# A change to a kernel

A Trainium2 kernel in raw Bass. Each change is traced through the code before it is run; then its result is given, and at the end why.

## The inputs

From the reference program:

~~~python
D_MODEL = 1024
BATCH = 1
SEQ = 256
DEPTH = 2
DEC_BATCH = 8
DEC_SEQ = 1
PAST_LEN = 2048
PAGE_SIZE = 128
N_A = DEPTH // 2
N_B = DEPTH - N_A
PLE_DIM = 256
CONV_W = 31
N_HEADS = 16
QK_NOPE = 64
QK_ROPE = 32
V_HEAD = 64
Q_LORA = 384
KV_LORA = 256
ROPE_THETA = 10000.0
SCALE = 1.0 / math.sqrt(QK_NOPE + QK_ROPE)
N_GROUPS = 4
EXPERTS_PER_GROUP = 8
N_EXPERTS = N_GROUPS * EXPERTS_PER_GROUP
TOP_K = 2
EXPERT_FF = 512
MOE_BLOCK = 128
Q_BLOCK = 128
EPS = 1e-6
kernel_name = 'yoco_conformer_mla_hmoe_step'
~~~

The reference program's inputs, by name, type and shape:

~~~text
x_prompt: float32 [1, 256, 1024]
x_sample: float32 [8, 1, 1024]
cache_conv: float32 [1, 8, 30, 1024]
cache_latent: float32 [160, 128, 256]
cache_kpe: float32 [160, 128, 32]
page_table: int32 [8, 16]
p_prompt: float32 [2, 1, 256, 256]
p_sample: float32 [2, 8, 1, 256]
g_mix: float32 [2, 1024]
g_ffn: float32 [2, 1024]
g_ple: float32 [2, 1024]
g_final: float32 [1024]
conv_w_in: float32 [1, 1024, 2048]
conv_b_in: float32 [1, 2048]
conv_w_dw: float32 [1, 31, 1024]
conv_b_dw: float32 [1, 1024]
conv_ln_g: float32 [1, 1024]
conv_ln_b: float32 [1, 1024]
conv_w_out: float32 [1, 1024, 1024]
conv_b_out: float32 [1, 1024]
g_kv_in: float32 [1024]
w_dkv: float32 [1024, 256]
g_kv_lat: float32 [256]
w_kr: float32 [1024, 32]
w_uk: float32 [256, 16, 64]
w_uv: float32 [256, 16, 64]
w_dq: float32 [1, 1024, 384]
g_q_lat: float32 [1, 384]
w_uq: float32 [1, 384, 1536]
w_o: float32 [1, 1024, 1024]
w_group: float32 [2, 1024, 4]
b_group: float32 [2, 4]
w_inner: float32 [2, 1024, 4, 8]
b_inner: float32 [2, 4, 8]
w_exp_gate: float32 [2, 32, 1024, 512]
w_exp_up: float32 [2, 32, 1024, 512]
w_exp_down: float32 [2, 32, 512, 1024]
w_ple_gate: float32 [2, 1024, 1024]
b_ple_gate: float32 [2, 1024]
w_ple_proj: float32 [2, 256, 1024]
~~~

## The kernel

This version passes the check below. Parts that the changes do not touch are left out, as marked.

~~~python
from contextlib import ExitStack
import concourse.bass as bass
from concourse import mybir
import numpy as np
F32 = mybir.dt.float32
BF16 = mybir.dt.bfloat16
I32 = mybir.dt.int32
U32 = mybir.dt.uint32
ALU = mybir.AluOpType
ACT = mybir.ActivationFunctionType
AX = mybir.AxisListType
P = 128
D = 1024
DC = D // P
SEQ = 256
NB = 8
T = SEQ + NB
TILES = [(0, P), (P, P), (SEQ, NB)]
PAST = 2048
PAGE = 128
PAGES = PAST // PAGE
CW = 31
CTX = CW - 1
H = 16
NOPE, ROPE, VH = 64, 32, 64
QL, KL = 384, 256
QC, KC = QL // P, KL // P
SCALE = float(1.0 / np.sqrt(NOPE + ROPE))
# ... lines 29 to 39 left out
PER = P // SLOT
# ... lines 41 to 47 left out
J = PAST // P
CACHE = J * (KL + ROPE)
UP = 2 * DC * FF
# ... lines 51 to 53 left out
SHIFT = SEQ + PER * (STEPS - 1)
# ... lines 55 to 67 left out
def constants():
    c = np.zeros((P, NCONST), np.float32)
    def put(name, rows, value):
        a, n = CONST[name]
        c[rows, a:a + n] = value
    i = np.arange(P)
    put("ident", slice(None), np.eye(P))
    put("before", slice(None), i[:, None] < i[None, :])
    diagonal = np.where(i[None, :] <= i[:, None], 0.0, NEG)
    put("mask", slice(None), np.concatenate([diagonal, np.zeros((P, P)), diagonal], axis=1))
    pos = np.concatenate([np.arange(SEQ), np.full(NB, PAST)]).astype(np.float32)
    half = ROPE // 2
# ... lines 80 to 82 left out
    both = np.concatenate([cos, cos, -sin, sin], axis=0)
    put("rope", slice(0, 64), both)
    put("rope", slice(64, 128), both)
    put("iota", slice(None), np.arange(WIDE)[None, :])
    put("steps", slice(None), SLOT * np.arange(1, 9)[None, :])
    put("valid", slice(None), np.stack([i < n for _, n in TILES], axis=1))
    put("heads", slice(None), (i[:, None] % 32) == np.arange(H)[None, :])
    put("own", slice(0, NB), (i[None, :] // H) == np.arange(NB)[:, None])
    put("sub", slice(None), (i % 8)[:, None])
    put("slot_of", slice(None), P * np.arange(E // PER)[None, :] + i[:, None])
    put("group_at", slice(None), WIDE * np.arange(GROUPS + 3)[None, :] - P)
    put("over_of", slice(None), SLOT * E + P * np.arange(MAX_OVER // PER)[None, :] + i[:, None])
    put("fold", slice(None), (i % SLOT)[:, None] == np.arange(SLOT)[None, :])
# ... lines 96 to 100 left out
        self.sem = ctx.enter_context(nc.semaphore(name))
        self.base = 0
    def at(self, n):
        return self.base + n
    def ended(self, n):
        self.base += n
def setup_state(nc, ctx):
    s = Names()
    def sb(name, shape, dt=F32):
        return ctx.enter_context(nc.sbuf_tensor(name, shape, dt))
    def sem(name, layer):
        return ctx.enter_context(nc.semaphore(f"{name}{layer}"))
# ... lines 113 to 116 left out
    s.uT = sb("uT", [P, DC, T])
# ... lines 118 to 125 left out
    s.ps = ctx.enter_context(nc.psum_tensor("ps", [P, 8, 512], F32))
# ... lines 127 to 134 left out
    s.sums = Count(ctx, nc, "sums")
# ... lines 136 to 183 left out
    s.second = Count(ctx, nc, "second")
# ... lines 185 to 207 left out
    for layer in range(2):
# ... lines 209 to 218 left out
        s.over_sems.append(ov)
# ... lines 220 to 223 left out
def col(s, name, rows=slice(None)):
    a, n = CONST[name]
    return s.const[rows, a:a + n]
# ... lines 227 to 234 left out
def turn(pe, s, g, pieces, banks=4):
    if g >= banks:
        sem = (s.turned_out_dve, s.turned_out_act)[g % 2]
        pe.wait_ge(sem.sem, (g - banks) // 2 + 1)
    for src, at in pieces:
# ... lines 240 to 242 left out
        last = pe.transpose(s.ps[0:m, 8 - banks + g % banks, at:at + n], src, col(s, "ident", slice(0, n))[:, 0:n])
    last.then_inc(s.turned.sem, 1)
def turned_copy(nc, engine, s, g, copies, banks=4, on_act=None):
    on_act = g % 2 == 1 if on_act is None else on_act
    engine.wait_ge(s.turned.sem, g + 1)
    bank = s.ps[:, 8 - banks + g % banks, :]
# ... lines 249 to 272 left out
def cols_of(m, n, at=0):
    return lambda bank: bank[0:m, at:at + n]
# ... lines 275 to 277 left out
def setup_stage(nc, s, io):
    with ExitStack() as ctx:
        rows = ctx.enter_context(nc.sbuf_tensor("vec_rows", [P, 2, P], F32))
# ... lines 281 to 284 left out
        for c in range(DC):
            groups.append(([(xin[0:n, i, c * P:(c + 1) * P], t0) for i, (t0, n) in enumerate(TILES)],
                           [(s.hT[:, c, :], cols_of(P, T))]))
        groups.append(([(rows[:, 0, :], 0), (rows[0:NVEC - P, 1, :], P)], [(s.vec[:], cols_of(P, NVEC))]))
        for half in range(2):
            groups.append(([(taps[:, (4 * half + c) * P:(4 * half + c + 1) * P], c * CW) for c in range(4)],
                           [(s.taps[:, 4 * half:4 * half + 4, :].rearrange("p c k -> p (c k)"),
                             cols_of(P, 4 * CW))]))
        with nc.Block() as block:
# ... lines 294 to 302 left out
            def _(act):
                def load(dst, src):
                    act.dma_start(dst, src).then_inc(s.small_in.sem, 16)
                load(rows[:, 0, :], io["vectors"][0:P])
                load(rows[0:NVEC - P, 1, :], io["vectors"][P:NVEC])
# ... lines 308 to 372 left out
    n.squares_on_act, n.squares_on_dve, n.sums, n.root_on_act, n.apply = \
# ... lines 374 to 377 left out
def conv_stage(nc, s, io, ctxT):
    with ExitStack() as ctx:
        def sb(name, shape):
            return ctx.enter_context(nc.sbuf_tensor(name, shape, F32))
# ... lines 382 to 398 left out
        odd = sb("odd", [P, 2, SEQ])
        moved = late[:, :].rearrange("p (q c k) -> p q c k", q=PER, c=DC)
        part = sb("sample_part", [P, DC, NB])
        norm = rms_norm(nc, s, s.hT, s.uT, VEC["g_mix"], sq)
# ... lines 403 to 406 left out
        for c in range(DC):
            groups.append(([(ctx_rows[:, i, c * P:(c + 1) * P], 120 * i) for i in range(2)],
                           [(ctxT[:, c, :], cols_of(P, NB * CTX))]))
        for i in range(2):
            for k in range(PLE // P):
                groups.append(([(pin[0:n, i, j, k * P:(k + 1) * P], t0) for j, (t0, n) in enumerate(TILES)],
                               [(s.pT[:, i, k, :], cols_of(P, T))]))
        s.groups += len(groups)
        with nc.Block() as block:
            @block.sync
            def _(sp):
# ... lines 418 to 423 left out
                for i in range(2):
                    early.append((pin[:, i, 0:2, :], io["p_prompt"][i, 0].rearrange("(i p) d -> p i d", p=P)))
                    early.append((pin[0:NB, i, 2, :], io["p_sample"][i].rearrange("b s d -> (b s) d")))
# ... lines 427 to 446 left out
            def _(pe):
                norm.sums(pe)
                for m in range(DC):
# ... lines 450 to 452 left out
                    for half in range(2):
                        a = half * D + m * P
                        for k in range(DC):
                            if m == 0 and half == 0:
                                pe.wait_ge(s.normed.sem, norm.ready(k))
                            last = pe.matmul(s.ps[:, 2 * (m % 2) + half, 0:T], w_in[:, k, a:a + P], s.uT[:, k, :],
# ... lines 459 to 466 left out
                for i in range(len(pe_chunks)):
# ... lines 468 to 471 left out
                    for j in range(STEPS):
                        for q in range(PER):
                            last = pe.matmul(s.ps[SLOT * q:SLOT * (q + 1), 4 + i, 0:SEQ], diag[:, i % 2, q, j, :],
                                             copies_of[:, i % 2, q, PER * j:PER * j + SEQ],
# ... lines 476 to 478 left out
            def _(act):
# ... lines 480 to 506 left out
                for i, c in enumerate(pe_chunks):
                    act.wait_ge(s.conv_tap.sem, s.conv_tap.at(i + 1))
                    b = VEC["b_dw"] + c
                    nc.scalar.activation(acc[:, c, 0:SEQ], s.ps[:, 4 + i, 0:SEQ], ACT.Identity, bias=s.vec[:, b:b + 1])
# ... lines 511 to 519 left out
            def _(dve):
# ... lines 521 to 547 left out
                for j, c in enumerate(dve_chunks):
                    dve.wait_ge(s.conv_z.sem, s.conv_z.at(c + 1))
                    b = VEC["b_dw"] + c
                    even = acc[:, c, 0:SEQ]
                    for k in range(CW):
                        w, out = s.taps[:, c, k:k + 1], (even, odd[:, j % 2, :])[k % 2]
                        if k == 0:
                            tap = V.tensor_scalar(out, z[:, c, 0:SEQ], w, s.vec[:, b:b + 1], ALU.mult, ALU.add)
                        elif k == 1:
                            if j >= 2:
                                dve.wait_ge(s.conv_acc.sem, s.conv_acc.at((j - 1) * (CW + 1)))
                            tap = V.tensor_scalar(out, z[:, c, k:k + SEQ], w, None, ALU.mult)
                        else:
                            dve.wait_ge(s.conv_acc.sem, s.conv_acc.at(n - 1))
                            tap = V.scalar_tensor_tensor(out=out, in0=z[:, c, k:k + SEQ], scalar=w, in1=out,
# ... lines 563 to 573 left out
                link(V.tensor_reduce(part[:], ctx4, AX.X, ALU.add))
# ... lines 575 to 583 left out
                new = acc[:, :, SEQ:T]
                link(V.tensor_tensor(new, z[:, :, CTX + SEQ:CTX + T],
                                     s.taps[:, :, CTX:CW].broadcast_to([P, DC, NB]), ALU.mult))
                link(V.tensor_tensor(new, new, part[:], ALU.add))
# ... lines 588 to 596 left out
        for half in range(2):
            four = range(4 * half, 4 * half + 4)
            groups.append(([(z[:, c, SEQ:SEQ + CTX], (c % 4) * P) for c in four],
                           [(tail[:, 512 * half:512 * half + 512], cols_of(CTX, 512))]))
            groups.append(([(z[:, c, CTX + SEQ:CTX + T], (c % 4) * P) for c in four],
                           [(last_rows[:, 512 * half:512 * half + 512], cols_of(NB, 512))]))
# ... lines 603 to 621 left out
        def silu(act):
# ... lines 623 to 627 left out
            for c in range(DC):
                act.wait_ge(s.gated.sem, s.gated.at(DC + c + 1))
                b = VEC["ln_b"] + c
                nc.scalar.activation(s.uT[:, c, :], acc[:, c, :], ACT.Silu, bias=s.vec[:, b:b + 1])\
# ... lines 632 to 647 left out
        project_residual(nc, s, w_out, s.uT, DC, bias=VEC["b_out"], before=mean_and_squares,
# ... lines 649 to 715 left out
def expert_up(pe, s, up, xT, bank, ready=None):
# ... lines 717 to 730 left out
def route_stage(nc, s, io, layer, m):
    with ExitStack() as ctx:
        def sb(name, shape, dt=F32):
            return ctx.enter_context(nc.sbuf_tensor(f"{name}{layer}", shape, dt))
        rows = m.u_rows
        later, owner = sb("later", [1, MAX_OVER, E]), sb("owner", [1, MAX_OVER])
        squares = rows[:, :, :].rearrange("p i d -> p (i d)")[:, 0:DC * T].rearrange("p (c t) -> p c t", c=DC)
# ... lines 738 to 760 left out
        b, blk, row = sb("b", [P, 2, 3]), sb("blk", [P, 2, 3]), m.row
        norm = rms_norm(nc, s, s.hT, s.uT, VEC["g_ffn"] + DC * layer, squares)
        g0 = s.groups
        groups = []
        for i, (t0, n) in enumerate(TILES):
            for half in range(2):
                dst = rows[0:n, i, :].rearrange("t (c p) -> t c p", c=DC)[:, :, 64 * half:64 * half + 64]
                groups.append(([(s.uT[:, c, t0:t0 + n], (c % 4) * P) for c in range(4 * half, 4 * half + 4)],
                               [(dst, lambda bank, n=n: bank[0:n, :].rearrange("t (p c) -> t c p", c=DC))]))
        def busy(pe, n):
            for k in range(n):
                pe.matmul(s.ps[:, 3, 0:T], s.ones[:], s.uT[:, k % DC, :], start=True, stop=True)
        with nc.Block() as block:
# ... lines 774 to 777 left out
            def _(pe):
                norm.sums(pe)
                for k in range(DC):
                    pe.wait_ge(s.normed.sem, norm.ready(k))
                    last = pe.matmul(s.ps[0:G + E, 2, 0:T], s.router[:, layer, k, :], s.uT[:, k, :],
# ... lines 783 to 786 left out
                for i, (t0, n) in enumerate(TILES):
                    last = pe.transpose(s.ps[0:n, 0, 64 * i:64 * i + G + E], logitsT[:, t0:t0 + n],
                                        col(s, "ident", slice(0, G + E))[:, 0:G + E])
# ... lines 790 to 829 left out
            def _(dve):
# ... lines 831 to 834 left out
                V.tensor_copy(counting[:, 1, :], col(s, "before"))
# ... lines 836 to 935 left out
                link(V.tensor_tensor(later[:], col(s, "iota", slice(0, 1))[:, 0:MAX_OVER]
# ... lines 937 to 949 left out
def select(nc, s, sel, rel, at, first=0):
# ... lines 951 to 953 left out
        last = nc.vector.tensor_scalar(sel[:, i, :], slots, rel[:, bass.ds(at + i, 1)], None, ALU.is_equal)
    yield last
    for i in range(3):
        last = nc.vector.scalar_tensor_tensor(out=sel[:, i, :], in0=slots, scalar=rel[:, bass.ds(at + 3 + i, 1)],
                                              in1=sel[:, i, :], op0=ALU.is_equal, op1=ALU.add)
    yield last
def weigh(nc, m, rows, parts, slot_of):
    for k in range(TOPK):
        last = nc.vector.scalar_tensor_tensor(out=parts[0:rows, k, :], in0=m.wide[0:rows, 1, k, :], scalar=slot_of,
                                              in1=m.wide[0:rows, 0, k, :], op0=ALU.is_equal, op1=ALU.mult)
    yield last
    yield nc.vector.tensor_tensor(parts[0:rows, 0, :], parts[0:rows, 0, :], parts[0:rows, 1, :], ALU.add)
# ... lines 966 to 969 left out
def dispatched(pe, s, m, f, bank, at=0):
    for c in (2 * f, 2 * f + 1):
        for t, (_, rows) in enumerate(TILES):
            last = pe.matmul(s.ps[:, bank, (c % 2) * WIDE + at:(c % 2 + 1) * WIDE], rows_of(m, t, c),
                             m.sel[0:rows, t, at:WIDE], start=(t == 0), stop=(t == 2))
    return last
def dispatch_copy(copy, s, xT, f, bank, at=0):
    return copy(xT[:, 2 * f:2 * f + 2, at:WIDE],
                s.ps[:, bank, :].rearrange("p (c t) -> p c t", c=2)[:, :, at:WIDE])
def first_inputs(s):
    return s.uT[:, :, :].rearrange("p c t -> p (c t)")[:, 0:DC * WIDE].rearrange("p (c t) -> p c t", c=DC)
def experts_stage(nc, s, io, layer, m):
    with ExitStack() as ctx:
        def sb(name, shape):
            return ctx.enter_context(nc.sbuf_tensor(f"{name}{layer}", shape, F32))
# ... lines 985 to 1011 left out
        def blocks_of(engine, n, block, quad_begins=None, quad_ends=None, after=None):
# ... lines 1013 to 1029 left out
        with nc.Block() as block:
# ... lines 1031 to 1074 left out
            def _(pe):
# ... lines 1076 to 1090 left out
                def widen(n):
# ... lines 1092 to 1094 left out
                    for k in range(TOPK):
                        for i, (t0, rows) in enumerate(TILES):
                            last = pe.matmul(s.ps[:, 6 + k, t0:t0 + rows], s.ones[0:rows, :], diag[0:rows, k, i, 0:rows],
# ... lines 1098 to 1177 left out
            def _(act):
# ... lines 1179 to 1181 left out
                def diagonal(source):
                    for k in range(TOPK):
                        for i, (_, rows) in enumerate(TILES):
                            last = nc.scalar.activation(diag[0:rows, k, i, 0:rows],
                                                        col(s, "ident", slice(0, rows))[:, 0:rows], ACT.Copy,
                                                        scale=source[0:rows, k, i:i + 1])
# ... lines 1188 to 1224 left out
                for c in range(DC):
                    act.wait_ge(s.added.sem, s.added.at(DC * (quads - 1) + c + 1))
                    gain = VEC["g_ple"] + DC * layer + c
                    nc.scalar.activation(s.uT[:, c, :], s.hT[:, c, :], ACT.Copy, scale=s.vec[:, gain:gain + 1])\
# ... lines 1229 to 1335 left out
def moe(nc, s, io, layer, on_sync=None):
    with ExitStack() as ctx:
        def sb(name, shape, dt=F32):
            return ctx.enter_context(nc.sbuf_tensor(f"{name}{layer}", shape, dt))
        m = Names()
        m.gates, m.row = sb("gates", [P, TOPK, 3]), sb("row", [P, TOPK, 3])
# ... lines 1342 to 1364 left out
def ple_stage(nc, s, io, layer, m, on_sync=None):
    last = layer == 1
    sums = 2 if last else 3
    v = ple_views(s)
    w, _ = ple_weights(s)
    with ExitStack() as ctx:
# ... lines 1371 to 1377 left out
        with nc.Block() as block:
# ... lines 1379 to 1381 left out
            def _(pe):
                def gate_products(c):
                    if c >= 2:
                        pe.wait_ge(s.scaled.sem, s.scaled.at(c - 1))
                    for k in range(DC):
                        mm = pe.matmul(s.ps[:, c % 2, 0:T], w[:, k, c * P:(c + 1) * P], s.uT[:, k, :],
# ... lines 1388 to 1392 left out
                def turn_rows(c):
# ... lines 1394 to 1398 left out
                    pe.transpose(s.ps[0:NB, 3, (c % 4) * P:(c % 4 + 1) * P], v.latent_in[:, c, SEQ:T],
# ... lines 1400 to 1425 left out
            def _(act):
# ... lines 1427 to 1441 left out
                if last:
# ... lines 1443 to 1450 left out
                    act.dma_start(io["out_y_prompt"][0, P:SEQ], y[:, 1, :]).then_inc(s.stores.sem, 16)
# ... lines 1452 to 1503 left out
def attention_weights(s):
    w = Names()
    at = [0]
    def part(slot, k, n):
        a = at[0]
        at[0] = a + k * n
        return up_room(s, slot)[:, a:a + k * n].rearrange("p (k n) -> p k n", k=k)
    w.kr = part(0, DC, 2 * ROPE)
    w.dkv = part(0, DC, KL)
    w.dq = part(0, DC, QL)
    w.uk = part(0, KC, H * NOPE)
    at[0] = 0
    w.uq = part(1, QC, H * P)
    w.uv = part(1, KC, H * VH)
    at[0] = 0
    w.o = part(PLE_SLOT, DC, D)
    return w
def load_attention(sp, s, io, w):
# ... lines 1522 to 1525 left out
    load(w.kr[:, :, 0:ROPE], io["w_kr"].rearrange("(k p) n -> p k n", p=P), 0)
    load(w.dq, io["w_dq"][0].rearrange("(k p) n -> p k n", p=P), 1)
    uq = w.uq.rearrange("p k (h n) -> p k h n", n=P)
    src = io["w_uq"][0].rearrange("(k p) (h n) -> p k h n", p=P, n=NOPE + ROPE)
    for k in range(QC):
        load(uq[:, k, :, 0:NOPE + ROPE], src[:, k], 2)
    load(w.uk, io["w_uk"].rearrange("(k p) h n -> p k (h n)", p=P), 3)
    load(w.uv, io["w_uv"].rearrange("(k p) h n -> p k (h n)", p=P), 3)
def dense(pe, s, bank, w, a, m, xT, kc, cols=slice(0, T), ready=None):
# ... lines 1535 to 1538 left out
        last = pe.matmul(s.ps[0:m, bank, 0:n], w[:, k, a:a + m], xT[:, k, cols], start=(k == 0), stop=(k == kc - 1))
# ... lines 1540 to 1586 left out
def mla_stage(nc, s, io):
    w = attention_weights(s)
    with ExitStack() as ctx:
        def sb(name, shape, stack=ctx, dt=F32):
            return stack.enter_context(nc.sbuf_tensor(name, shape, dt))
        cT = sb("cT", [P, KC, T])
        kpe = sb("kpeT", [ROPE, T])
        oT = sb("oT", [P, DC, T])
        c_new = sb("c_new", [NB, KL])
        qlat = sb("qlat", [P, KC, NB, 32])
        idx = sb("cache_rows", [P, NB], dt=I32)
        top, total = sb("s_max", [P, NB]), sb("s_sum", [P, NB])
        prompt = ExitStack()
        at = [0]
        def part(rows, *shape):
            a, n = at[0], int(np.prod(shape))
            at[0] = a + n
            names = "abc"[:len(shape)]
            split = f"p ({' '.join(names)}) -> p {' '.join(names)}"
            return s.w_ple[0:rows, :, :].rearrange("p k n -> p (k n)")[:, a:a + n]\
# ... lines 1607 to 1613 stand in the diff
        V = up_room(s, 0)[:, CACHE:a], up_room(s, 1)[:, CACHE:a]
        scores = up_room(s, 0)[:, UP - 3 * P:UP], up_room(s, 1)[:, a:a + 3 * P]
        rope = CONST["rope"][0]
        def roped(dst, bank, at, width=T, per_token=None):
            def result(V_, bank, link):
                cos = s.const[at:at + ROPE, rope:rope + T]
                sin = s.const[at + ROPE:at + 2 * ROPE, rope:rope + T]
                link(V_.tensor_tensor(tmp[at:at + ROPE, 0, :], bank[at:at + ROPE, 0:T], cos, ALU.mult))
                link(V_.tensor_tensor(tmp[at:at + ROPE, 1, :], bank[at + ROPE:at + 2 * ROPE, 0:T], sin, ALU.mult))
                add = V_.tensor_tensor(dst, tmp[at:at + ROPE, 0, :], tmp[at:at + ROPE, 1, :], ALU.add)
                if per_token is None:
                    return add
                link(add)
                return V_.tensor_tensor(dst, dst, per_token, ALU.mult)
            return result
        early = ExitStack()
        tmp = sb("rope_parts", [P, 2, T], early)
        raw = sb("latent_raw", [P, KC, T], early)
        raw_q = sb("query_latent_raw", [P, QC, T], early)
        rstd2 = sb("latent_rstd", [P, T], early)
# ... lines 1634 to 1642 left out
        half = ROPE // 2
# ... lines 1644 to 1650 left out
        def pool_part(pool):
# ... lines 1652 to 1654 left out
            G_.tensor_copy(w.kr[:, :, ROPE:ROPE + half], w.kr[:, :, half:ROPE])
            G_.tensor_copy(w.kr[:, :, ROPE + half:2 * ROPE], w.kr[:, :, 0:half]).then_inc(s.swapped.sem, 1)
# ... lines 1657 to 1659 left out
            G_.tensor_copy(idx[:], pagesf[:])
            G_.memset(qlat[:], 0.0)
            G_.memset(qpe[:], 0.0)
# ... lines 1663 to 1665 left out
            a = NOPE + ROPE
            G_.tensor_copy(uq[:, :, a:a + half], uq[:, :, NOPE + half:a])
            G_.tensor_copy(uq[:, :, a + half:a + ROPE], uq[:, :, NOPE:NOPE + half])
# ... lines 1669 to 1683 left out
        def rotary_key(pe, b):
            pe.wait_ge(s.swapped.sem, s.swapped.at(1))
            return dense(pe, s, b, w.kr, 0, 2 * ROPE, v.latent_in, DC)
# ... lines 1687 to 1693 left out
        chunked(nc, s, [("dve", invert),
                        ("pe", lambda pe: pe.wait_ge(s.attn_in[0].sem, s.attn_in[0].at(32))),
                        latent(0), latent(1), ("dve", raw_squares),
                        ("job", rotary_key, roped(kpe[:], None, 0, per_token=s.rstd[0:ROPE, :])),
# ... lines 1698 to 1703 left out
        def query(h):
            rot = roped(QT[NOPE:NOPE + ROPE, h, :], None, NOPE)
# ... lines 1706 to 1709 left out
        def keys(j):
            def result(V_, bank, link):
                V_.tensor_copy(KT[0:NOPE, 2 * j, :], bank[0:NOPE, 0:SEQ])
                return V_.tensor_copy(KT[0:NOPE, 2 * j + 1, :], bank[NOPE:P, 0:SEQ])
            return ("job", lambda pe, b: dense(pe, s, b, w.uk, j * P, P, cT, KC, slice(0, SEQ)), result)
        def values(i, half):
            def products(pe, b):
                for k in range(KC):
                    last = pe.matmul(s.ps[:, b, :], cT[:, k, i * P:(i + 1) * P],
                                     w.uv[:, k, 512 * half:512 * half + 512], start=(k == 0), stop=(k == KC - 1))
                return last
            return ("job", products,
                    lambda V_, bank, link: V_.tensor_copy(V[i][:, 512 * half:512 * half + 512], bank))
        query_norm = rms_norm(nc, s, raw_q, cq, VEC["g_q"], sb("query_squares", [P, QC, T], early), chunks=QC)
        def queries_act(act):
            query_norm.squares_on_act()
            query_norm.root_on_act(act)
            nc.scalar.copy(KT[NOPE:NOPE + ROPE, :, :],
                           kpe[:, 0:SEQ].rearrange("p (a t) -> p a t", a=1).broadcast_to([ROPE, H, SEQ]))
        chunked(nc, s, [("dve", lambda dve: query_norm.squares_on_dve()),
                        ("pe", lambda pe: pe.wait_ge(s.attn_in[3].sem, s.attn_in[3].at(32))),
                        keys(0), keys(1), ("pe", query_norm.sums), keys(2), keys(3), ("dve", query_norm.apply)]
                + [keys(j) for j in range(4, H // 2)] + [query(h) for h in range(H)]
                + [values(i, half) for i in range(2) for half in range(2)], on_act=queries_act,
                act_results={H // 2 + h: lambda bank, h=h: nc.scalar.copy(QT[0:NOPE, h, :], bank[0:NOPE, 0:T])
                             for h in range(H)})
        early.close()
        rows = sb("latent_rows", [P, 3, KL], prompt)
        kpe_rows = s.rstd[:, 0:3 * ROPE].rearrange("p (i c) -> p i c", i=3)
        ccT = sb("cacheT", [P, KC, PAST], prompt)
        ukT = ccT[:, :, :].rearrange("p k t -> p (k t)")[:, 0:H // 2 * KL].rearrange("p (j c) -> p j c", c=KL)
        caches = cache_views(s)
        groups = []
        for j in range(H // 2):
            groups.append(([(w.uk[:, k, j * P:(j + 1) * P], k * P) for k in range(KC)],
                           [(ukT[:, j, :], cols_of(P, KL))]))
        for i, (t0, n) in enumerate(TILES):
            groups.append(([(cT[:, c, t0:t0 + n], c * P) for c in range(KC)],
                           [(rows[0:n, i, :], cols_of(n, KL))]))
        for i, (t0, n) in enumerate(TILES):
            groups.append(([(kpe[:, t0:t0 + n], 0)], [(kpe_rows[0:n, i, :], cols_of(n, ROPE))]))
        g0 = s.groups
        def turned(g):
            return (g + 1) // 2, g // 2
        with nc.Block() as block:
            @block.sync
            def _(sp):
                on_dve, on_act = turned(g0 + len(groups))
                sp.wait_ge(s.turned_out_dve.sem, on_dve)
                sp.wait_ge(s.turned_out_act.sem, on_act)
                out = [(io["out_latent_prompt"][0].rearrange("(i p) c -> p i c", p=P), rows[:, 0:2, :]),
                       (io["out_kpe_prompt"][0].rearrange("(i p) c -> p i c", p=P), kpe_rows[:, 0:2, :]),
                       (io["out_latent_sample"].rearrange("b s c -> (b s) c"), rows[0:NB, 2, :]),
# ... lines 1763 to 1766 left out
            def _(pool):
                load_cache(pool, s, io, caches, idx, 0)
            @block.tensor
            def _(pe):
                for k, (pieces, _) in enumerate(groups):
                    turn(pe, s, g0 + k, pieces)
                on_dve, on_act = turned(g0 + H // 2)
                pe.wait_ge(s.turned_out_dve.sem, on_dve)
                pe.wait_ge(s.turned_out_act.sem, on_act)
                pe.wait_ge(s.gated.sem, s.gated.at(1))
                for k in range(KC):
                    for j in range(H // 2):
                        a = (k * H + 2 * j) * NB
                        last = pe.matmul(s.ps[:, 0, a:a + 2 * NB], ukT[:, j, k * P:(k + 1) * P], q_pairs[:, j, :],
                                         start=True, stop=True)
                last.then_inc(s.pe.sem, 1)
            @block.scalar
            def _(act):
                for k, (_, copies) in enumerate(groups):
                    if (g0 + k) % 2 == 1:
                        turned_copy(nc, act, s, g0 + k, copies)
            @block.vector
            def _(dve):
                for a in range(2):
                    last = nc.vector.tensor_copy(q_pairs[a * NOPE:(a + 1) * NOPE, :, a * NB:(a + 1) * NB],
                                                 QT[0:NOPE, a:H:2, SEQ:T])
                last.then_inc(s.gated.sem, 1)
                for k, (_, copies) in enumerate(groups):
                    if (g0 + k) % 2 == 0:
                        turned_copy(nc, dve, s, g0 + k, copies)
                on_dve, on_act = turned(g0 + len(groups))
# ... lines 1798 to 1804 stand in the diff
                    nc.vector.tensor_copy(qlat[:, k, :, 0:H].rearrange("p b h -> p h b"),
                                          s.ps[:, 0, a:a + H * NB].rearrange("p (h b) -> p h b", b=NB))
        s.groups += len(groups)
        s.pe.ended(1)
        s.gated.ended(1)
        ob = w.uk.rearrange("p k n -> p (k n)").rearrange("p (b c) -> p b c", c=KL)
        attention(nc, s, io, QT, KT, V, ccT, qlat, qpe, caches, idx, top, total, ob, oT, probs, scores)
        s.stores.ended(64)
        prompt.close()
        sample_outputs(nc, s, io, w, cT, kpe, c_new, qlat, qpe, ob, top, total, oT)
        def loads(sp):
            first_up(sp, s, io, 1, 0)
            first_up(sp, s, io, 1, 1)
            load_ple_proj(sp, s, io, 1)
        project_residual(nc, s, w.o, oT, DC,
                         before=lambda pe: pe.wait_ge(s.attn_in[4].sem, s.attn_in[4].at(16)),
                         on_sync=loads)
def cache_views(s):
    rooms = up_room(s, 0), up_room(s, 1)
    return [(room[:, 0:J * KL].rearrange("p (j c) -> p j c", j=J),
             room[:, J * KL:CACHE].rearrange("p (j c) -> p j c", j=J)) for room in rooms]
def load_cache(pool, s, io, caches, idx, b):
    latent_rows = io["cache_latent"].rearrange("n (s a) c -> (n s) (a c)", a=J)
    kpe_rows = io["cache_kpe"].rearrange("n (s a) c -> (n s) (a c)", a=J)
    for dst, src in zip(caches[b % 2], (latent_rows, kpe_rows)):
        pool.indirect_dma_start(out=dst.rearrange("p j c -> p (j c)"), out_offset=None, in_=src,
                                in_offset=bass.IndirectOffsetOnAxis(ap=idx[:, b:b + 1], axis=0))\
            .then_inc(s.cache_in[b % 2].sem, 16)
def attention(nc, s, io, QT, KT, V, ccT, qlat, qpe, caches, idx, top, total, ob, oT, probs, sc):
    with ExitStack() as ctx:
        def sb(name, shape):
            return ctx.enter_context(nc.sbuf_tensor(name, shape, F32))
        pr, pT = probs
# ... lines 1838 to 1849 stand in the diff
            for q in range(4):
# ... lines 1851 to 1858 stand in the diff
        with nc.Block() as block:
            @block.gpsimd
            def _(pool):
                for b in range(1, NB):
                    if b >= 2:
                        pool.wait_ge(s.att_o.sem, s.att_o.at(b - 1))
                    load_cache(pool, s, io, caches, idx, b)
            @block.sync
            def _(sp):
                sp.wait_ge(s.stores.sem, s.stores.at(64))
            @block.tensor
            def _(pe):
                def turns(b, first, last):
                    for n in range(first, last):
                        turn(pe, s, first_of(b, n), groups_of(b)[n][0], 2)
                def head_scores(h):
                    if h >= 2:
                        pe.wait_ge(s.head_s.sem, s.head_s.at(h - 1))
                    for i, (a, n) in enumerate(tiles):
                        last = pe.matmul(s.ps[:, 2 + h % 2, a:a + n], QT[:, h, i * P:(i + 1) * P], KT[:, h, 0:n],
# ... lines 1879 to 1883 left out
                        pe.wait_ge(s.head_pt.sem, s.head_pt.at(h))
                    for k in range(3):
                        last = pe.transpose(s.ps[:, 4, k * P:(k + 1) * P], pr[:, h % 2, k * P:(k + 1) * P],
                                            col(s, "ident"))
                    last.then_inc(s.head_turned.sem, 1)
                def head_out(h):
                    pe.wait_ge(s.head_pt.sem, s.head_pt.at(h + 1))
                    if h >= 1:
                        pe.wait_ge(s.head_oe.sem, s.head_oe.at(h))
                    r = VH * (h % 2)
                    out = s.ps[r:r + VH, 5, :]
                    pe.matmul(out[:, 0:SEQ], V[0][:, h * VH:(h + 1) * VH], pT[:, h % 2, 0:SEQ],
                              start=True, stop=False)
                    pe.matmul(out[:, P:SEQ], V[1][:, h * VH:(h + 1) * VH], pT[:, h % 2, SEQ:3 * P],
                              start=False, stop=True).then_inc(s.head_o.sem, 1)
                def sample_scores(b):
                    done = g0 + per * (b + 1)
                    pe.wait_ge(s.turned_out_dve.sem, (done + 1) // 2)
                    pe.wait_ge(s.turned_out_act.sem, done // 2)
                    for k in range(KC):
# ... lines 1904 to 1912 stand in the diff
                    for i in range(4):
                        last = pe.transpose(s.ps[:, 0, i * P:(i + 1) * P], spr[:, i * P:(i + 1) * P], col(s, "ident"))
                    last.then_inc(s.att_turned.sem, 1)
                def sample_out(b):
                    pe.wait_ge(s.att_pt.sem, s.att_pt.at(b + 1))
                    if b >= 1:
                        pe.wait_ge(s.att_oe.sem, s.att_oe.at(b))
                    for i in range(4):
                        for g in range(PER):
                            last = pe.matmul(s.ps[32 * g:32 * g + 32, 1, 0:KL], spT[:, i, 32 * g:32 * g + 32],
                                             caches[b % 2][0][:, 4 * g + i, :], start=(i == 0), stop=(i == 3))
                    last.then_inc(s.att_o.sem, 1)
                for b in range(NB):
                    h = 2 * b
                    pe.wait_ge(s.cache_in[b % 2].sem, s.cache_in[b % 2].at(32 * (b // 2 + 1)))
                    turns(b, 0, 2)
# ... lines 1929 to 1945 stand in the diff
                sample_out(NB - 1)
            @block.vector
            def _(dve):
                link = chained(dve, s.dve)
                V_ = nc.vector
                def turns(b, first, last):
                    for n in range(first, last):
                        if first_of(b, n) % 2 == 0:
                            if b >= 1 and n < 2:
                                dve.wait_ge(s.att_qk.sem, s.att_qk.at(b))
                            turned_copy(nc, dve, s, first_of(b, n), groups_of(b)[n][1], 2)
                def head_mask(h):
                    dve.wait_ge(s.head_qk.sem, s.head_qk.at(h + 1))
                    if h >= 2:
                        dve.wait_ge(s.head_exp.sem, s.head_exp.at(h - 1))
                    V_.scalar_tensor_tensor(out=sc[h % 2][:, :], in0=s.ps[:, 2 + h % 2, 0:3 * P], scalar=SCALE,
                                            in1=col(s, "mask"), op0=ALU.mult, op1=ALU.add)\
                        .then_inc(s.head_s.sem, 1)
                    dve.wait_ge(s.head_s.sem, s.head_s.at(h + 1))
                    V_.tensor_reduce(mx[:, h % 2, 0:1], sc[h % 2][:, 0:P], AX.X, ALU.max)
                    link(V_.tensor_reduce(mx[:, h % 2, 1:2], sc[h % 2][:, P:3 * P], AX.X, ALU.max))
# ... lines 1967 to 1974 left out
                    last.then_inc(s.head_p.sem, 1)
                def head_copy(h):
                    dve.wait_ge(s.head_o.sem, s.head_o.at(h + 1))
                    r = VH * (h % 2)
                    V_.tensor_copy(oT[r:r + VH, h // 2, 0:SEQ], s.ps[r:r + VH, 5, 0:SEQ])\
                        .then_inc(s.head_oe.sem, 1)
                def sample_max(b):
                    dve.wait_ge(s.att_qk.sem, s.att_qk.at(b + 1))
                    link(V_.tensor_reduce(top[:, b:b + 1], s.ps[:, 0, :], AX.X, ALU.max))
                    V_.tensor_scalar(bias[:, b:b + 1], top[:, b:b + 1], -SCALE, None, ALU.mult)\
                        .then_inc(s.att_max.sem, 1)
                def sample_turned(b):
                    dve.wait_ge(s.att_turned.sem, s.att_turned.at(b + 1))
                    V_.tensor_copy(spT[:].rearrange("p i r -> p (i r)"), s.ps[:, 0, :]).then_inc(s.att_pt.sem, 1)
                def sample_copy(b):
                    dve.wait_ge(s.att_o.sem, s.att_o.at(b + 1))
                    V_.tensor_copy(ob[:, b, :], s.ps[:, 1, 0:KL]).then_inc(s.att_oe.sem, 1)
                for b in range(NB):
                    h = 2 * b
                    turns(b, 0, 2)
# ... lines 1995 to 2009 stand in the diff
                sample_copy(NB - 1)
                s.n_link = link.made[0]
            @block.scalar
            def _(act):
                def turns(b, first, last):
                    for n in range(first, last):
                        if first_of(b, n) % 2 == 1:
                            if b >= 1 and n < 2:
                                act.wait_ge(s.att_qk.sem, s.att_qk.at(b))
                            turned_copy(nc, act, s, first_of(b, n), groups_of(b)[n][1], 2)
                def head_exp(h):
                    act.wait_ge(s.head_max.sem, s.head_max.at(h + 1))
                    if h >= 2:
                        act.wait_ge(s.head_turned.sem, s.head_turned.at(h - 1))
                    for i, (a, n) in enumerate(tiles):
                        last = nc.scalar.activation(pr[:, h % 2, a:a + n], sc[h % 2][:, a:a + n], ACT.Exp,
                                                    bias=mx[:, h % 2, i:i + 1], accum_out=sm[:, h % 2, i:i + 1])
                    last.then_inc(s.head_exp.sem, 1)
                def head_turned(h):
                    act.wait_ge(s.head_turned.sem, s.head_turned.at(h + 1))
                    if h >= 2:
                        act.wait_ge(s.head_o.sem, s.head_o.at(h - 1))
                    nc.scalar.copy(pT[:, h % 2, :], s.ps[:, 4, 0:3 * P]).then_inc(s.head_pt.sem, 1)
                def sample_exp(b):
                    act.wait_ge(s.att_max.sem, s.att_max.at(b + 1))
                    if b >= 1:
                        act.wait_ge(s.att_turned.sem, s.att_turned.at(b))
                    nc.scalar.activation(spr[:], s.ps[:, 0, :], ACT.Exp, bias=bias[:, b:b + 1], scale=SCALE,
                                         accum_out=total[:, b:b + 1]).then_inc(s.att_exp.sem, 1)
                for b in range(NB):
# ... lines 2040 to 2051 stand in the diff
        for c in (s.head_qk, s.head_s, s.head_max, s.head_exp, s.head_p, s.head_turned, s.head_pt, s.head_o,
                  s.head_oe):
            c.ended(H)
        s.dve.ended(s.n_link)
        s.groups += per * NB
def sample_outputs(nc, s, io, w, cT, kpe, c_new, qlat, qpe, ob, top, total, oT):
    with ExitStack() as ctx:
        def sb(name, shape):
            return ctx.enter_context(nc.sbuf_tensor(name, shape, F32))
        s_new, s_all = sb("s_new", [NB, H]), sb("s_all", [NB, P])
        topT, sumT, alpha = sb("s_topT", [NB, PER, 32]), sb("s_sumT", [NB, PER, 32]), sb("s_alpha", [NB, PER, 32])
        best, p_new, den = sb("s_best", [NB, 32]), sb("s_p_new", [NB, 32]), sb("s_den", [NB, 32])
        tmp = sb("s_tmp", [NB, PER, 32])
        p_own = sb("s_p_own", [NB, NB, H])
        alphaT = sb("s_alphaT", [P, NB])
        picked = sb("s_picked", [P, NB, H])
        olat = sb("s_olat", [P, KC, NB * H])
        with nc.Block() as block:
            @block.sync
            def _(sp):
                first_down(sp, s, io, 1, 0)
                first_down(sp, s, io, 1, 1)
            @block.tensor
            def _(pe):
                pe.transpose(s.ps[0:NB, 0, 0:P], top[:], col(s, "ident"))
                pe.transpose(s.ps[0:NB, 0, P:2 * P], total[:], col(s, "ident"))
# ... lines 2078 to 2084 stand in the diff
                             col(s, "ident", slice(0, NB))[:, 0:NB]).then_inc(s.pe.sem, 1)
                pe.wait_ge(s.gated.sem, s.gated.at(2))
                for k in range(KC):
                    out = s.ps[:, 3, k * P:(k + 1) * P]
                    pe.matmul(out, c_new[:, k * P:(k + 1) * P], p_own[:].rearrange("c b h -> c (b h)"),
                              start=True, stop=False)
                    for b in range(NB):
                        last = pe.matmul(out[:, b * H:(b + 1) * H], ob[:, b, k * P:(k + 1) * P], picked[:, b, :],
                                         start=False, stop=(b == NB - 1))
                last.then_inc(s.pe.sem, 1)
                pe.wait_ge(s.gated.sem, s.gated.at(3))
                for h in range(H):
                    r = VH * (h % 2)
                    for k in range(KC):
                        rhs = olat[:, k, :].rearrange("p (b h) -> p b h", h=H)[:, :, h]
                        last = pe.matmul(s.ps[r:r + VH, 4, (h // 2) * NB:(h // 2 + 1) * NB],
                                         w.uv[:, k, h * VH:(h + 1) * VH], rhs, start=(k == 0), stop=(k == KC - 1))
                last.then_inc(s.pe.sem, 1)
            @block.scalar
            def _(act):
# ... lines 2105 to 2108 left out
            def _(dve):
# ... lines 2110 to 2114 left out
                link(V_.tensor_tensor(s_all[:], s.ps[0:NB, 1, 0:P], col(s, "own", slice(0, NB)), ALU.mult))
# ... lines 2116 to 2130 left out
                link(V_.tensor_tensor(p_own[:], col(s, "own", slice(0, NB)).rearrange("c (b h) -> c b h", h=H),
# ... lines 2132 to 2142 left out
                V_.tensor_copy(oT[:, :, SEQ:T], s.ps[:, 4, 0:DC * NB].rearrange("p (j b) -> p j b", b=NB))
# ... lines 2144 to 2169 left out
_OUTS = [("y_prompt", (1, SEQ, D)), ("y_sample", (NB, 1, D)), ("conv_prompt", (1, 1, CTX, D)),
         ("conv_sample", (1, NB, CTX, D)), ("latent_prompt", (1, SEQ, KL)), ("kpe_prompt", (1, SEQ, ROPE)),
         ("latent_sample", (NB, 1, KL)), ("kpe_sample", (NB, 1, ROPE))]
# ... lines 2173 to 2192 left out
~~~

## The check

Each version is built for the chip and then run in the instruction-level simulator with its race detector on. The run must end, and the outputs must be finite and agree with the reference within bounds. A version can fail by a data race, a semaphore race, a deadlock, NaN or inf, wrong values, a read of memory that it has not written, or a refusal by the build. The simulator fills memory that was never written with NaN and refuses most reads of bytes that still belong to an earlier tile.

## Change 1, to the kernel above

~~~diff
--- before.py
+++ after.py
@@ -1607,7 +1607,7 @@
                 .rearrange(split, **dict(zip(names[1:], shape[1:])))
         QT = part(NOPE + ROPE, H, T)
         KT = part(NOPE + ROPE, H, SEQ)
-        qpe = part(ROPE, NB, 32)
+        qpe = part(P, NB, 32)
         probs = part(P, 2, 3 * P), part(P, 2, 3 * P)
         q_pairs = part(P, H // 2, 2 * NB)
         a = CACHE + H * VH
@@ -1798,7 +1798,9 @@
                 dve.wait_ge(s.turned_out_dve.sem, on_dve)
                 dve.wait_ge(s.turned_out_act.sem, on_act)
                 nc.vector.tensor_copy(c_new[:], rows[0:NB, 2, :])
-                nc.vector.tensor_copy(qpe[:, :, 0:H].rearrange("p b h -> p h b"), QT[NOPE:NOPE + ROPE, :, SEQ:T])
+                for j in range(PER):
+                    nc.vector.tensor_copy(qpe[ROPE * j:ROPE * (j + 1), :, 0:H].rearrange("p b h -> p h b"),
+                                          QT[NOPE:NOPE + ROPE, :, SEQ:T])
                 dve.wait_ge(s.pe.sem, s.pe.at(1))
                 for k in range(KC):
                     a = k * H * NB
@@ -1838,12 +1840,12 @@
         mx = sb("row_max", [P, 2, 2])
         sm = sb("row_sum", [P, 2, 2])
         tiles = [(0, P), (P, 2 * P)]
-        cpT = s.uT[0:ROPE, :, :].rearrange("p c t -> p (c t)")[:, 0:PAST]
+        cpT = s.uT[:, :, :].rearrange("p c t -> p (c t)")[:, 0:PAST // PER]
         spr = sb("s_probs", [P, 512])
         spT = sb("s_probsT", [P, PER, P])
         bias = sb("s_bias", [P, NB])
         g0 = s.groups
-        per = 12
+        per = 9
         def groups_of(b):
             c, r = caches[b % 2]
             out = []
@@ -1851,8 +1853,8 @@
                 for k in range(KC):
                     out.append(([(c[:, 4 * q + j, k * P:(k + 1) * P], j * P) for j in range(4)],
                                 [(ccT[:, k, 512 * q:512 * q + 512], cols_of(P, 512))]))
-                out.append(([(r[:, 4 * q + j, :], j * P) for j in range(4)],
-                            [(cpT[:, 512 * q:512 * q + 512], cols_of(ROPE, 512))]))
+            out.append(([(r[:, 4 * q:4 * q + 4, :].rearrange("p j c -> p (j c)"), q * P) for q in range(4)],
+                        [(cpT, cols_of(P, 512))]))
             return out
         def first_of(b, group):
             return g0 + per * b + group
@@ -1904,9 +1906,11 @@
                         for g in range(PER):
                             pe.matmul(s.ps[32 * g:32 * g + 32, 0, :], qlat[:, k, b, :],
                                       ccT[:, k, 512 * g:512 * g + 512], start=(k == 0), stop=False)
-                    for g in range(PER):
-                        last = pe.matmul(s.ps[32 * g:32 * g + 32, 0, :], qpe[:, b, :],
-                                         cpT[:, 512 * g:512 * g + 512], start=False, stop=True)
+                    for j in range(PER):
+                        rows = slice(ROPE * j, ROPE * (j + 1))
+                        for g in range(PER):
+                            last = pe.matmul(s.ps[32 * g:32 * g + 32, 0, j * P:(j + 1) * P], qpe[rows, b, :],
+                                             cpT[rows, g * P:(g + 1) * P], start=False, stop=True)
                     last.then_inc(s.att_qk.sem, 1)
                 def sample_turn(b):
                     pe.wait_ge(s.att_exp.sem, s.att_exp.at(b + 1))
@@ -1929,17 +1933,17 @@
                     head_scores(h)
                     if b >= 1:
                         sample_turn(b - 1)
-                    turns(b, 2, 4)
+                    turns(b, 2, 3)
                     head_scores(h + 1)
                     if b >= 1:
                         sample_out(b - 1)
-                    turns(b, 4, 6)
+                    turns(b, 3, 5)
                     head_turn(h)
+                    turns(b, 5, 6)
+                    head_out(h)
                     turns(b, 6, 8)
-                    head_out(h)
-                    turns(b, 8, 10)
                     head_turn(h + 1)
-                    turns(b, 10, 12)
+                    turns(b, 8, 9)
                     head_out(h + 1)
                     sample_scores(b)
                 sample_turn(NB - 1)
@@ -1995,15 +1999,15 @@
                     head_mask(h)
                     if b >= 1:
                         sample_turned(b - 1)
-                    turns(b, 2, 4)
+                    turns(b, 2, 3)
                     if b >= 1:
                         sample_copy(b - 1)
                     head_divide(h)
                     head_mask(h + 1)
-                    turns(b, 4, 8)
+                    turns(b, 3, 6)
                     head_divide(h + 1)
                     head_copy(h)
-                    turns(b, 8, 12)
+                    turns(b, 6, 9)
                     head_copy(h + 1)
                     sample_max(b)
                 sample_turned(NB - 1)
@@ -2040,12 +2044,12 @@
                     h = 2 * b
                     turns(b, 0, 2)
                     head_exp(h)
-                    turns(b, 2, 6)
+                    turns(b, 2, 5)
                     head_turned(h)
                     head_exp(h + 1)
-                    turns(b, 6, 10)
+                    turns(b, 5, 8)
                     head_turned(h + 1)
-                    turns(b, 10, 12)
+                    turns(b, 8, 9)
                     sample_exp(b)
         for c in (s.att_qk, s.att_exp, s.att_turned, s.att_pt, s.att_o, s.att_oe, s.att_max):
             c.ended(NB)
@@ -2078,7 +2082,7 @@
                 for k in range(KC):
                     pe.matmul(s.ps[0:NB, 1, 0:NB * H].rearrange("c (b h) -> c b h", h=H), cT[:, k, SEQ:T],
                               qlat[:, k, :, 0:H], start=(k == 0), stop=False)
-                pe.matmul(s.ps[0:NB, 1, 0:NB * H].rearrange("c (b h) -> c b h", h=H), kpe[:, SEQ:T], qpe[:, :, 0:H],
+                pe.matmul(s.ps[0:NB, 1, 0:NB * H].rearrange("c (b h) -> c b h", h=H), kpe[:, SEQ:T], qpe[0:ROPE, :, 0:H],
                           start=False, stop=True).then_inc(s.pe.sem, 1)
                 pe.wait_ge(s.gated.sem, s.gated.at(1))
                 pe.transpose(s.ps[:, 2, 0:NB], alpha[:].rearrange("b g h -> b (g h)"),
~~~

### Trace

1. The hunks in order.
- `qpe = part(P, NB, 32)`: 128 partitions instead of 32, inside `s.w_ple`.
- The DVE copy into `qpe` becomes four copies, to partitions 0, 32, 64 and 96.
- `cpT` becomes `s.uT`, 128 partitions by `PAST // PER` columns. `per` goes from 12 to 9.
- `groups_of`: four kpe groups become one, with four 128-column pieces.
- `sample_scores`: four K=32 products become sixteen, over row slices of `qpe` and `cpT`, into PSUM bank 0.
- PE, DVE and ACT: new ranges of `turns`, with PE `head_out(h)` moved between turns 5 and 6.
- `sample_outputs`: `qpe[0:ROPE, :, 0:H]`.

2. Value of PER. `PER = P // SLOT`, and `s.ps[SLOT * q:SLOT * (q + 1), ...]` is used with q over PER. The untouched loop `for g in range(PER)` with `ccT[:, k, 512 * g:...]` over 2048 columns gives PER=4. So `cpT` has 512 columns, and `ROPE * j` is 0, 32, 64, 96.

3. Does the larger `qpe` push the views after it? `part` advances by `int(np.prod(shape))` without the rows: 8*32 = 256 words before and after. `probs` and `q_pairs` keep their places. The new bytes are partitions 32..127 of qpe's own column range, which no other `part` view covers. The pool writes them in `G_.memset(qpe[:], 0.0)`, which follows the new shape, so columns 16..31 of each head row are zero on all four quadrants. The DVE copies come in a later block. No unwritten byte is read.

4. The four copies: source `QT[64:96, :, 256:264]` viewed as 32 x 16 x 8, destination 32 x 8 x 16 permuted to h, b. Shapes agree. There is one SBUF input, so the two-input quadrant hazard does not arise. Destinations are disjoint. PE first reads qpe in the attention block, after this block closes. The `q_pairs` copies already read QT from the same engine, and nobody writes QT there.

5. Layout of `cpT`. Piece q is `r[:, 4q:4q+4, :]`, strides 32 and 1, so (j c) merges into 128 contiguous columns. Its transpose puts partition 32j+c, column 128q+p equal to r[p, 4q+j, c]. The old form had column 512q+128j+p at partition c. The product for (j, g) reads rows 32j.. and columns 128g.., that is r[p, 4g+j, c], and writes columns 128j+p of quadrant g. This is the old destination. For j=3, g=2: r index 11, the old columns 1024+384. Equal. `sample_out` uses `4 * g + i` for the same order, so values agree.

6. Are the PSUM bits right? For each g the k=0 matmul has start=True over the whole bank in quadrant g, so all 512 columns are set; k=1 adds. The sixteen small products have start=False and add each column once. Quadrant g's start clears only its own quadrant. stop=True has no observable effect by the Trainium skill's PSUM page. The sums are complete.

7. Are the operands legal? lhsT `qpe[rows, b, :]` and rhs `cpT[rows, ...]` both start at 32j, the output at 32g; the TensorE page admits 0/32/64/96 for both. The question left is concurrency: row tiles 0..3 all write bank 0, quadrant g. The PSUM page warns that two TensorE writes from different row tiles into one bank and quadrant collide. (j=0, g=0) and (j=1, g=0) are four instructions apart, columns disjoint, with no semaphore between. On silicon, 128-column matmuls in different row groups can overlap, so this is a real exposure. By that same skill, MATMULs start and complete in program order, which settles data order but not the bank collision. Whether the check's detector reports a PE against PE bank conflict is not printed. This stays open as the main risk.

8. Is a free `cpT` guaranteed on partitions 32..127? `s.uT` is used by `norm` stages and as `first_inputs`; within attention only `cpT` names it, and `sample_outputs` and `project_residual(... oT ...)` do not read it. The old view already overwrote partitions 0..31 of uT up to column 2047, so a live whole-tensor value there would not have survived. Closed on the printed lines.

9. Parity with per=9. First groups are g0, g0+9, g0+18, so the engine of a given n alternates with b. Every test uses `first_of(b, n) % 2`, and banks are 6 + g%2. `done = g0 + per * (b + 1)`, with `(done + 1) // 2` evens and `done // 2` odds, is exact for odd totals: g0=0, b=0 gives 5 and 4. n=0 and n=1 fall on different engines for either parity, so both DVE and ACT wait for `att_qk.at(b)` before overwriting `ccT` or `cpT`. The kpe group n=8 comes later on either engine. `s.groups += per * NB` adds 72, matching the turns.

10. Coverage. PE: 0-1, 2, 3-4, 5, 6-7, 8. DVE: 0-1, 2, 3-5, 6-8. ACT: 0-1, 2-4, 5-7, 8. Each is 0..8 once.

11. Deadlock. Turn n waits for copy n-2.
- Turn 4 needs copy 2. DVE reaches it after head_mask(h) and sample_turned(b-1), both fed by earlier PE work; ACT after head_exp(h).
- sample_out(b-1) on PE needs att_pt from sample_turned(b-1), ahead of DVE's turn 2 copy. Closed.
- head_turn(h) needs head_divide(h), which follows sample_copy(b-1), fed by sample_out before it.
- Turn 5 needs copy 3: DVE after head_mask(h+1), whose scores are issued; ACT in 2-4, whose PE turns precede head_turn(h).
- head_out(h) needs ACT head_turned(h), which follows only copies up to 4. Turns 2..4 are issued.
- Turn 7 needs copy 5: ACT after head_exp(h+1), fed by head_mask(h+1), which DVE runs before its copies 3-5. DVE itself needs only turn 5, issued.
- head_turn(h+1) needs head_divide(h+1) after copies up to 5. Turn 8 needs copy 6: DVE after head_copy(h), fed by head_out(h); ACT before head_turned(h+1).
- head_out(h+1) needs head_turned(h+1), after copies up to 7, and head_copy(h), which precedes DVE's 6-8. sample_scores needs copy 8; ACT takes it after head_turned(h+1), DVE after turn 8.
With b=0 the sample parts fall away. At b=7 the tail is unchanged. Next b: turn 0 needs the previous copy 7, which is already waited for. No cycle.

12. Cache reuse. `load_cache(b)` waits `att_o.at(b - 1)`, the end of sample_out(b-2), issued on PE after turn 8 of b-2. MATMULs complete in program order, so r has been read.

13. `sample_outputs`: `kpe[:, SEQ:T]` and `qpe[0:ROPE, :, 0:H]` both have 32 partitions from 0, with the same values as before.

14. Weighing: layout, counts, parity and schedule all close. The riskiest new access is the sixteen row-tiled products into bank 0; their data are closed by the disjoint `j * P` columns and PE program order, but the row-tile collision is not closed for silicon and would be reported as a race if modelled. The forecast is a pass, with that as the runner-up.

Verdict before the run: it passes the check (chance of passing: 74 in 100).

### Result

The version failed with a data race.

~~~text
PsumBankConflict: PSUM bank conflict (core 0): PE WRITE(ps) and the earlier PE WRITE(ps) both use PSUM bank 0, partitions 0-31, and nothing orders them: the earlier instruction is PE instruction #2685 and engine PE is only synchronized with PE instructions through #2674. PSUM collision: two Tensor Engine matmuls from different row tiles (stationary operands at SBUF partitions 0 and 32, tiling mode 32x32) write the same PSUM bank quadrant (partitions 0-31 and 0-31) without ordering. The PE array runs different row tiles of one tiling mode concurrently; on trn2 this is NRT error 1004 (PSUM_COLLISION) at 4 or more fp32 columns per matmul and silently wrong sums at 1-2 columns.
Prior Instruction I-7828 :  PE Matmult out=[dt.float32@ps_set:[[4096, 32], [1, 128]]] in=[dt.float32@uT_set:[[2112, 32], [1, 128]], dt.float32@area_set+32896:[[34816, 32], [1, 32]]] start_tensor_calc=False stop_tensor_calc=True tile_size=(32, 32) tile_position=(0, 0) 
Current Instruction I-7832 :  PE Matmult out=[dt.float32@ps_set+128:[[4096, 32], [1, 128]]] in=[dt.float32@uT_set+67584:[[2112, 32], [1, 128]], dt.float32@area_set+1147008:[[34816, 32], [1, 32]]] start_tensor_calc=False stop_tensor_calc=True tile_size=(32, 32) tile_position=(32, 0) 
~~~

## Trying a fix

Step 7 found this fault and left it open. Prior I-7828 is j=0, g=0 at tile_position (0, 0); current I-7832 is j=1, g=0 at (32, 0), `ps_set+128`. Both write bank 0, partitions 0-31. PE needs a completion wait between successive j.

~~~diff
--- before.py
+++ after.py
@@ -183,4 +183,5 @@
     s.normed = Count(ctx, nc, "normed")
     s.second = Count(ctx, nc, "second")
+    s.row_tile = Count(ctx, nc, "row_tile")
     s.swapped = Count(ctx, nc, "swapped")
     s.silued = Count(ctx, nc, "silued")
@@ -1909,4 +1910,7 @@
                     for j in range(PER):
                         rows = slice(ROPE * j, ROPE * (j + 1))
+                        if j >= 1:
+                            last.then_inc(s.row_tile.sem, 1)
+                            pe.wait_ge(s.row_tile.sem, s.row_tile.at((PER - 1) * b + j))
                         for g in range(PER):
                             last = pe.matmul(s.ps[32 * g:32 * g + 32, 0, j * P:(j + 1) * P], qpe[rows, b, :],
@@ -2058,4 +2062,5 @@
             c.ended(H)
         s.dve.ended(s.n_link)
+        s.row_tile.ended((PER - 1) * NB)
         s.groups += per * NB
 def sample_outputs(nc, s, io, w, cT, kpe, c_new, qlat, qpe, ob, top, total, oT):
~~~

Each row tile's g=3 product increments `row_tile`, and PE waits for it before the next row tile; matmuls complete in program order, so g=0..2 are covered too. Counts run 3b+1 to 3b+3, 24 in all. The j=3 product keeps its single `att_qk` increment. The new wait depends on issued matmuls only, so it adds no cycle. The risks are one more semaphore and a fault hidden behind the first; both look small. Chance of passing: 88 in 100.

The patched version stopped with an error in the simulator.

~~~text
RuntimeError: I-7833: start=False matmul into ps outside an open accumulation group in that PSUM bank (none started, already stopped, or the data belongs to another group): missing start=True?
~~~

### A second try, on top of the first

The first fault is gone and one that it hid now shows: the bank conflict is no longer reported, and the new message concerns accumulation groups. Each quadrant g opens its group in bank 0 with the k=0 product, `start=True`. Change 1 gives all sixteen small products `stop=True`, so the j=0 product of quadrant g ends the group. I-7833, likely j=1, g=0, then has `start=False` with no open group. Step 6 called the stop harmless, as it is on silicon, but the check follows it. The repair must leave each quadrant's group open until its j=3 product. `start=True` there would clear the bits and lose the latent part. The `picked` products of `sample_outputs` already stop only on the last slice, at b=7.

~~~diff
--- before.py
+++ after.py
@@ -1915,5 +1915,5 @@
                         for g in range(PER):
                             last = pe.matmul(s.ps[32 * g:32 * g + 32, 0, j * P:(j + 1) * P], qpe[rows, b, :],
-                                             cpT[rows, g * P:(g + 1) * P], start=False, stop=True)
+                                             cpT[rows, g * P:(g + 1) * P], start=False, stop=(j == PER - 1))
                     last.then_inc(s.att_qk.sem, 1)
                 def sample_turn(b):
~~~

Each quadrant now has one start at k=0, small products for j=0..2 without a stop, and one stop at j=3, before `att_qk` rises. Values and counts do not change. The risk is that the check tracks stops by column, leaving columns 0..383 open at the read in `sample_max`. The printed `picked` and `head_out` products stop on part of their columns and pass, which speaks against it. Chance of passing: 90 in 100.

The patched version passed the check.

The run confirms that the conflict report is gone and that leaving each group open until j=3 is accepted; the patched version was not run on a chip. The patch cures the collision. It gives up overlap between different quadrants of successive row tiles, such as j=0, g=3 and j=1, g=0. "Each row tile's g=3 product increments `row_tile`" is false for j=3, which increments only `att_qk`.

## Why change 1 failed

The rule is in the PSUM page of the Trainium skill: two TensorE writes from different row tiles of one tiling mode must not meet in one bank and 32-partition quadrant, whatever their columns. Before the change the four K=32 products all read `qpe` from partition 0, so they shared one row tile and only g, the column tile, varied.

The second rule is the simulator's: in this kernel a product with `start=False` needs an accumulation group still open in its bank and quadrant. Before the change each quadrant had one rotary product, so its stop was also the last.

A chip would be harmed by the first fault: the page measured error 1004 at 4 or more fp32 columns, and these products write 128. It would not be harmed by the second, since the stop flag has no observable effect there.

The trace in hindsight. Step 7 found the exact pair, (j=0, g=0) and (j=1, g=0), and the rule, then left it open because "Whether the check's detector reports a PE against PE bank conflict is not printed". Step 14 then ranked that below a pass.

The printed evidence was enough to rank it first: the check runs a race detector and fails a version by a data race, and the PSUM page gives a measured error for such writes at widths far below 128 columns. The program order of MATMULs gives no protection against this collision.

Step 6's "The sums are complete" holds for the flag arithmetic only; with colliding writes it does not follow. Step 14's statement that the data "are closed by the disjoint `j * P` columns and PE program order" fails for the same reason. Step 7 noted no wait between the pair, which was correct.

Step 6 also passed over a second fault. It took the stop flag's lack of effect on the chip as enough, but the simulator closes the group on it. The version before the change stopped each quadrant once, on its last product, and sixteen stops departed from that. The patched version stops each quadrant once again.

To carry over. When a change gives TensorE products operands that start at different partitions, so that they lie in different row tiles of one tiling mode, check that no two of those row tiles write the same PSUM bank and quadrant without a wait or an explicit drain between them, even at disjoint columns. For the simulator, check also that no product of an accumulation group stops it in a quadrant before the last product of that group there.
